# A change to a kernel

A Trainium2 kernel in raw Bass. Each change is traced through the code before it is run; then its result is given, and at the end why.

## The inputs

From the reference program:

~~~python
D_MODEL = 1024
BATCH = 1
SEQ = 1024
DEPTH = 2
CHUNK = 64
Q_BLOCK = 128
HEAD_DIM = 64
EPS = 1e-5
NEG = -1e30
A_HEADS = 4
A_V_DIM = 2 * HEAD_DIM
B_HEADS = 4
B_KV_HEADS = 2
B_GROUP = B_HEADS // B_KV_HEADS
B_WINDOW = 128
B_WIN_CHUNKS = B_WINDOW // CHUNK
C_HEADS = 4
N_ALIBI = A_HEADS + B_HEADS
D_MIX = A_HEADS * A_V_DIM + B_HEADS * HEAD_DIM + C_HEADS * HEAD_DIM
D_FF = 4 * D_MODEL
SPLIT_SIZES = (
    A_HEADS * 2 * HEAD_DIM,
    A_HEADS * 2 * HEAD_DIM,
    A_HEADS * A_V_DIM,
    B_HEADS * HEAD_DIM,
    B_KV_HEADS * HEAD_DIM,
    B_KV_HEADS * HEAD_DIM,
    C_HEADS * HEAD_DIM,
    C_HEADS * HEAD_DIM,
    C_HEADS * HEAD_DIM,
    C_HEADS,
)
D_IN = sum(SPLIT_SIZES)
kernel_name = "hybrid_diff_swa_sink_fox_block"
_drawn_inputs = setup_inputs
def setup_inputs(seed: int = 0) -> dict:
    key = jax.random.key(seed)
    ks = jax.random.split(key, 13)
    nrm = jax.random.normal
    f32 = jnp.float32
    x = nrm(ks[0], (BATCH, SEQ, D_MODEL), f32)
    w_in = nrm(ks[1], (DEPTH, D_MODEL, D_IN), f32) * D_MODEL ** -0.5
    a_lambda = 0.1 * nrm(ks[2], (DEPTH, 4, HEAD_DIM), f32)
    a_subln = 1.0 + 0.02 * nrm(ks[3], (DEPTH, A_V_DIM), f32)
    b_sinks = 0.5 * nrm(ks[4], (DEPTH, B_HEADS), f32)
    c_fbias = 3.0 + 0.5 * nrm(ks[5], (DEPTH, C_HEADS), f32)
    w_out = nrm(ks[6], (DEPTH, D_MIX, D_MODEL), f32) * D_MIX ** -0.5
    g_mix = 1.0 + 0.02 * nrm(ks[7], (DEPTH, D_MODEL), f32)
    g_mlp = 1.0 + 0.02 * nrm(ks[8], (DEPTH, D_MODEL), f32)
    w_up = nrm(ks[9], (DEPTH, D_MODEL, D_FF), f32) * D_MODEL ** -0.5
    w_down = nrm(ks[10], (DEPTH, D_FF, D_MODEL), f32) * D_FF ** -0.5
    g_final = 1.0 + 0.02 * nrm(ks[11], (D_MODEL,), f32)
    return {"x": x, "w_in": w_in, "a_lambda": a_lambda, "a_subln": a_subln, "b_sinks": b_sinks,
            "c_fbias": c_fbias, "w_out": w_out, "g_mix": g_mix, "g_mlp": g_mlp,
            "w_up": w_up, "w_down": w_down, "g_final": g_final}
def setup_inputs(seed=0):
    import zlib
    import numpy as np
    out = dict(_drawn_inputs(seed))
    spreads = {}
    factors = {'a_subln': 4.618, 'b_sinks': 37.517, 'g_final': 23.147, 'c_fbias': 22.976, 'g_mlp': 4.792}
    for name, (base, spread) in spreads.items():
        noise = np.random.default_rng([zlib.crc32(name.encode()), seed]).standard_normal(out[name].shape)
        drawn = base * np.exp(spread * noise) if base else spread * noise
        out[name] = __import__('jax').numpy.asarray(drawn.astype(out[name].dtype))
    for name, factor in factors.items():
        out[name] = (out[name] * factor).astype(out[name].dtype)
    return out
~~~

## The kernel

This version passes the check below. Parts that the changes do not touch are left out, as marked.

~~~python
import math
from contextlib import ExitStack
import numpy as np
import concourse.bass as bass
from concourse import mybir
F32 = mybir.dt.float32
F32R = mybir.dt.float32r
ALU = mybir.AluOpType
ACT = mybir.ActivationFunctionType
AX = mybir.AxisListType
P = 128
BANK = 512
# ... lines 13 to 31 left out
def hybrid_encoder(nc, x, w_in, a_lambda, a_subln, b_sinks, c_fbias, w_out, g_mix, g_mlp,
                   w_up, w_down, g_final, out):
    _, S, D = x.shape
# ... lines 35 to 75 left out
    NP = (F // P - NPLAIN) // 2
# ... lines 77 to 150 left out
    for t in range(NT):
# ... lines 152 to 154 left out
        for k, (n, s) in enumerate(now):
            if s.turns_v is not None:
                continue
# ... lines 158 to 212 left out
    PROD = 7
    P1, P5, P6, P2, P7, P3, P4 = range(PROD)
    T1, T2, T3, T4 = range(4)
    C11, C22, C12, C21 = range(4)
    assert NPLAIN == 2 and NP == 15
    KEPT = [P5, P7, P1, P2, P3, P6, P4]
    KORD = [0, 2, 4, 6, 1, 3, 5, 7]
    PHASES = [((P1, 0), (P7, 0)), ((P5, 0), (P6, 0)), ((P3, 0), (P2, 0)),
              ((P1, 1), (P7, 1)), ((P5, 1), (P6, 1)), ((P3, 1), (P2, 1)), ((P4, 0), (P4, 1))]
# ... lines 222 to 232 left out
    for g in range(STEPS):
        SUMS_AT.append(sums)
        u = 2 * g
        wanted = {(P1, P7): [("A11", ("split", u)), ("A21", ("split", u + 1))],
                  (P5, P6): [("A22", ("sum", sums)), ("A21", ("split", u)), ("A11", ("kept", u + 1))],
                  (P3, P2): [("S2", ("split", u)), ("A12", ("split", u + 1))],
                  (P4, P4): [("A22", ("split", u)), ("A22b", ("split", u + 1))]}[kinds(g)]
        mine = {}
        for name, spent in wanted:
            if kinds(g) == (P4, P4):
# ... lines 243 to 249 left out
        sums += {(P1, P7): 1, (P5, P6): 2, (P3, P2): 1, (P4, P4): 0}[kinds(g)]
# ... lines 251 to 258 left out
    with ExitStack() as ctx:
# ... lines 260 to 305 left out
        a_hi, a_lo, t_hi, t_lo, t_raw, c_block, c_pair, s_sum, t2_tile = [], [], [], [], [], [], [], [], []
        for l in range(DEPTH):
# ... lines 308 to 317 left out
            c_block.append([c_rows[:, b, H:S] for b in range(4)])
            c_pair.append(c_rows[:, 0:2, H:S])
            s_sum.append([place(f"s_sum{l}_{b}", [P, NC // 2, P], c_at + 32 * KB + 4 * KB * b + 2 * KB) for b in range(3)])
# ... lines 321 to 428 left out
        a_summed = sem("a_summed")
        a_hi_done = sem("a_hi_done")
        a_split = sem("a_split")
# ... lines 432 to 438 left out
        c_stored = {b: sem(f"c_stored{b}") for b in (C11, C22, C21)}
        t13_made = sem("t13_made")
        t2_made = sem("t2_made")
        t4_made = sem("t4_made")
        t13_stored = sem("t13_stored")
        t2_stored = sem("t2_stored")
        t4_stored = sem("t4_stored")
        v_loaded = sem("v_loaded")
        v_made = sem("v_made")
        v_stored = sem("v_stored")
        b_loaded = [sem(f"b_loaded{j}") for j in range(8)]
        b_hi_done = sem("b_hi_done")
        b_split = sem("b_split")
        d_loaded = [sem(f"d_loaded{t}") for t in range(4)]
        d_summed = sem("d_summed")
        d_hi_done = sem("d_hi_done")
        d_split = sem("d_split")
        d_kept = [sem(f"d_kept{m}") for m in range(4)]
        unit_done = sem("unit_done")
        d_added = sem("d_added")
        far_made = sem("far_made")
        block = ctx.enter_context(nc.Block())
        def w_dram(matrix, l):
            return matrix[l].rearrange("(c p) n -> p c n", p=P)
        def w_slot(l, done):
            return (DONE * l + done) % 2
        def bank_of(l, half):
            return (NHALF * l + half.index) % 2
        def pair_bank(n, which):
            if n % 2 == 0:
                return ps[2][:, 0:BANK] if which == "Z" else ps[3][:, 0:BANK] if which == "X" else ps[3][:, BANK:2 * BANK]
            return ps[1][:, 0:BANK] if which == "Z" else ps[0][:, 0:BANK] if which == "X" else ps[0][:, BANK:2 * BANK]
# ... lines 471 to 477 stand in the diff
            if (n, i) == (0, P4):
                return
            if (n, i) == (1, P4):
                engine.wait_ge(ring_stored[1], 32 * (l + 1))
            elif n:
                engine.wait_ge(product, products(l, n - 1, i))
            elif i == P3:
                engine.wait_ge(ring_stored[0], 32 * (l + 1))
            elif i in (P1, P2):
                engine.wait_ge(slab_done, DONE * l + FFN_DONE + NPLAIN - 1)
            elif i in (P6, P7):
                engine.wait_ge(slab_done, DONE * l + FFN_DONE + NPLAIN)
        def a_source(l, i):
            first, second = slice(0, P), slice(P, 2 * P)
            return {P1: a_raw[:, 0, :, first], P2: a_raw[:, 1, :, first], P4: a_raw[:, 1, :, second],
                    P5: s_sum[l][0][:], P6: s_sum[l][1][:], P7: s_sum[l][2][:], P3: s_sum[l][0][:]}[i]
        def raw_of(g, side):
            name = {P1: "A11", P7: "A21", P5: "A21", P6: "A11", P3: "S2", P2: "A12", P4: "A22b" if side else "A22"}[kinds(g)[side]]
            return LOAD_OF[g][name]
        def loaded_count(l, t, nth):
            return 16 * (TILE_LOADS[t] * l + nth + 1)
        def region_of(l, f):
            return (l + f) % 2
        def out_index(g, side):
            return 2 * g + side if g < STEPS - 4 else 2 * (STEPS - 4) + g - (STEPS - 4)
        def at_slab(half):
            return slice(half.side * BANK, (half.side + 1) * BANK)
        @block.sync
        def _(sp):
# ... lines 507 to 517 left out
            for l in range(DEPTH):
# ... lines 519 to 538 left out
                        sp.wait_ge(cum_ready, l + 1)
                        sp.dma_start(cum_saved[l].rearrange("(h s) -> h s", h=CH), cum[P - CH:P]).then_inc(cum_stored, 16)
                wo = w_dram(w_out, l)
                def load_out(k):
                    load(l, OUT + k if k < 4 else OUT + k + 1, halves_of(wo[:, :, k * P:(k + 1) * P]))
                def restore(c):
                    sp.wait_ge(turned, NHALF * l + mix_ready[c])
                    sp.dma_start(xt[:, c], x_saved[:, c]).then_inc(x_back[c], 16)
                for k in range(3):
                    load_out(k)
                for c in range(LATE):
                    restore(c)
                load_out(3)
                c0 = chunk_of(LATE)
                load(l, EXTRA, [(w_raw[:, NPARTIAL * i:NPARTIAL * (i + 1)].rearrange("p a n -> p (a n)"),
                                 wo[:, c0 + i, 0:NPARTIAL * P]) for i in range(2)])
                load_out(4)
                restore(6)
                load_out(5)
                load_out(6)
                restore(7)
                load_out(7)
                up = w_dram(w_up, l).rearrange("p c (m n) -> m p c n", n=P)
                up_pair = w_up[l].rearrange("(h c p) n -> h p c n", p=P, h=2)
                down = w_down[l].rearrange("(g c p) (m n) -> g m p c n", p=P, c=NC, n=P)
                def load_a(n, h):
                    if n == 0:
                        sp.wait_ge(ss_done, 2 * l + 1)
                        sp.wait_ge(last_done, NPARTIAL * (l + 1))
                        if l:
# ... lines 569 to 576 stand in the diff
                    sp.wait_ge(u_squared, (NPLAIN + 4 * NP) * l + m + 1)
                    for dst, at in ((kept(P2 if m else P1, -1), 0), (kept(P3, -1) if m else plain_saved, H)):
                        sp.dma_start(dst, ring[m][:, at:at + H]).then_inc(ring_stored[m], 16)
                def kept(i, n):
                    return b_saved[KEPT.index(i), (n + 1) // 2, :, (n + 1) % 2]
                def store_block(n, b):
                    sp.wait_ge(u_squared, (NPLAIN + 4 * NP) * l + NPLAIN + 4 * n + b + 1)
                    sp.dma_start(kept({C11: P1, C22: P3, C21: P2}[b], n), c_block[l][b]).then_inc(c_stored[b], 16)
                both_t = b_saved[0:2].rearrange("i d p n s -> d n p i s")
                far_t = far[:].rearrange("p (i s) -> p i s", i=2)
                def store_t13(n):
                    sp.wait_ge(t13_made, NP * l + n + 1)
                    sp.dma_start(both_t[(n + 1) // 2, (n + 1) % 2], far_t).then_inc(t13_stored, 16)
                def store_t2(n):
                    sp.wait_ge(t2_made, NP * l + n + 1)
                    sp.dma_start(kept(P6, n), t2_tile[l][:]).then_inc(t2_stored, 16)
                def store_t4(n):
                    sp.wait_ge(t4_made, NP * l + n + 1)
                    sp.dma_start(kept(P4, n), t4_tile(l, n)).then_inc(t4_stored, 16)
                def load_plain(p, n):
                    sp.wait_ge(t13_stored, 16 * (NP * l + n))
                    if 4 * l + p:
                        sp.wait_ge(v_stored, 16 * (4 * l + p))
                    for m in range(NPLAIN):
                        sp.wait_ge(ring_stored[m], 32 * (l + 1))
                    first = kept((P1, P3, P3, P2)[p], -1)
                    second = (plain_saved, plain_saved, kept(P5, -1), kept(P6, -1))[p]
                    for src, at in ((first, 0), (second, H)):
                        sp.dma_start(far[:, at:at + H], src).then_inc(v_loaded, 16)
                def store_plain(p):
                    sp.wait_ge(v_made, 4 * l + p + 1)
                    sp.dma_start(kept((P5, P7, P6, P4)[p], -1), far[:, 0:H]).then_inc(v_stored, 16)
                down = w_down[l].rearrange("(n t p) d -> t p n d", p=P, t=2)
                def load_d(g, name):
                    t, nth, last = LOAD_OF[g][name]
                    f, m = g // 4, g % 4
                    if last is None:
                        if t == 0:
                            sp.wait_ge(product, products(l, NP - 1, P5))
                        elif t < 3:
                            sp.wait_ge(a_split, products(l, NP - 1, P4))
                        else:
                            sp.wait_ge(c_added, 4 * NP * (l + 1))
                    else:
                        how, at, before = last
                        if how == "sum":
                            sp.wait_ge(d_summed, NSUMS * l + at + 1)
                        else:
                            sp.wait_ge(d_split, UNITS * l + at + 1)
                        if how == "kept":
                            sp.wait_ge(d_kept[before % 4], 16 * (2 * l + (before // 4 >= 3) + 1))
                    group = PHASES[f][1 if name == "A22b" else 0][1]
                    if name == "S2":
                        sp.wait_ge(d_kept[m], 16 * (2 * l + group + 1))
                        src = s_saved[l, group, m]
                    else:
                        half, col = int(name[2]) - 1, (2 * m + int(name[1]) - 1) * P
                        src = down[half, :, NC * group:NC * (group + 1), col:col + P]
                    sp.dma_start(d_raw[t][:], src).then_inc(d_loaded[t], 16)
# ... lines 636 to 640 left out
                def load_b(f, j):
# ... lines 642 to 645 left out
                    if f == 0:
                        sp.wait_ge(product, products(l, NP - 1, (P5, P6, P7, P4)[j // 2]))
                    elif f == 1:
                        sp.wait_ge(product, products(l, NP - 1, P4))
                        if j == 0:
                            sp.wait_ge(c_stored[C11], 16 * NP * (l + 1))
                            sp.wait_ge(t13_made, NP * (l + 1))
                            sp.wait_ge(t4_stored, 16 * (NP * (l + 1) - 1))
                        elif j == 1:
                            sp.wait_ge(c_stored[C22], 16 * NP * (l + 1))
                            sp.wait_ge(t2_made, NP * (l + 1))
                        elif j == 2:
                            sp.wait_ge(t4_stored, 16 * NP * (l + 1))
                        elif j == 3:
                            sp.wait_ge(t2_stored, 16 * NP * (l + 1))
                            sp.wait_ge(c_stored[C21], 16 * NP * (l + 1))
                    else:
                        sp.wait_ge(unit_done, UNITS * l + 8 * (f - 2) + 6 + side + 1)
                    stored = {P1: c_stored[C11], P3: c_stored[C22], P2: c_stored[C21], P5: t13_stored, P7: t13_stored,
                              P6: t2_stored, P4: t4_stored}[i]
                    sp.wait_ge(stored, 16 * (NP * l + 2 * d + 1))
                    if d == 0:
                        if i in (P1, P2, P3):
                            sp.wait_ge(ring_stored[0 if i == P1 else 1], 32 * (l + 1))
                        else:
                            sp.wait_ge(v_stored, 64 * (l + 1))
                    at = 2 * j
                    sp.dma_start(b_raw[region_of(l, f)][:, at:at + 2], b_saved[KEPT.index(i), d]).then_inc(b_loaded[j], 16)
                for m in range(min(3, NPLAIN)):
                    load(l, FFN_LOAD + m, halves_of(up[m]))
                load_a(0, 0)
# ... lines 677 to 696 stand in the diff
                        store_plain(n - 2)
                    store_block(n, C11)
                    store_block(n, C22)
                load_d(0, "A21")
                store_t13(NP - 2)
                store_block(NP - 2, C21)
                store_t2(NP - 2)
                store_t4(NP - 2)
                load_b(0, 0)
                load_d(0, "A11")
# ... lines 707 to 721 stand in the diff
                load_b(1, 0)
                load_b(1, 1)
                for g in range(STEPS):
                    f, m = g // 4, g % 4
                    if f + 1 < NPH and m < 3:
                        load_b(f + 1, 2 * m + 2)
                        load_b(f + 1, 2 * m + 3)
                    if g + 1 < STEPS and kinds(g + 1) == (P5, P6):
                        keep_s2(g + 1)
                    if g + 2 < STEPS:
                        for name in LOAD_OF[g + 2]:
                            load_d(g + 2, name)
                    if f + 2 < NPH and m == 3:
                        load_b(f + 2, 0)
                        load_b(f + 2, 1)
            for i in range(4):
                w = D // 4
                sp.wait_ge(rows_done, sum(1 for c in range(2 * i + 2) if c not in BY_ACT))
                if any(c in BY_ACT for c in range(2 * i + 2)):
                    sp.wait_ge(rows_scaled, sum(1 for c in range(2 * i + 2) if c in BY_ACT))
                sp.dma_start(out_rows[:, :, i * w:(i + 1) * w], rows[:, :, i * w:(i + 1) * w]).then_inc(out_done, 16)
            sp.wait_ge(out_done, 4 * 16)
        @block.gpsimd
        def _(pool):
            pool.memset(par_raw[:], 0.0).then_inc(setup_pool, 1)
            pool.memset(ident_raw[:], 0.0).then_inc(setup_pool, 1)
            pool.memset(causal_raw[:], 0.0).then_inc(setup_pool, 1)
            pool.iota(far[:], [[-1, S]], base=S - P, channel_multiplier=1,
                      allow_small_or_imprecise_dtypes=True).then_inc(setup_pool, 1)
            pool.iota(near[:], [[-1, 2 * P]], base=P, channel_multiplier=1,
# ... lines 752 to 811 left out
        def _(act):
# ... lines 813 to 866 left out
            act.drain()
            A.activation(rms_col[:], row_sq[:], ACT.Sqrt, bias=eps[:, 0:1], scale=1.0 / D).then_inc(rms_done, 1)
            for l in range(DEPTH):
# ... lines 870 to 895 left out
                act.drain()
                A.activation(g_tmp, g_tmp, ACT.Exp, scale=-1.0)
                act.drain()
# ... lines 899 to 969 left out
                    if s.step in SCALE_AT and s.first:
                        rms_of_heads(*SCALE_AT[s.step])
                if slots[-1].summed is not None:
                    finish_o(slots[-1].summed)
                finish_o(NT - 1)
                rms_of_heads(3, 4)
                for half in MIX_LAST:
                    half_high(half)
                h_hi = wide_hi[there]
                for f, c in enumerate(OFIN):
                    act.wait_ge(evacuated, EVACS * l + IN + NPARTIAL + f + 1)
                    prepare(2 * l, f, c, h_hi, 2 * NC * l + NC + c)
                    if c in (4, 5):
                        split_load(l, OUT + c + 3)
                    if c >= 6:
                        split_load(l, FFN_LOAD + c - 6)
                def scale_t(c):
                    A.activation(t_raw[l][:, T3, c], xt[:, c, H:S], ACT.Copy,
                                 scale=param[:, 2 * NC * l + NC + c:2 * NC * l + NC + c + 1]).then_inc(t_scaled, 1)
                def t_high(i):
                    act.wait_ge(t_made, 8 * l + 4 + (T1, T3, T2, T4).index(i) + 1)
                    A.activation(t_hi[l][:, i], t_raw[l][:, i], ACT.Copy).then_inc(t_hi_done, 1)
                def square_ring(m):
                    act.wait_ge(evacuated, EVACS * l + FFN_EVAC + m + 1)
                    A.activation(ring[m % 2][:], ring[m % 2][:], ACT.Square).then_inc(u_squared, 1)
                def square_block(n, b):
                    act.wait_ge(c_added, 4 * (NP * l + n) + b + 1)
                    A.activation(c_block[l][b], c_block[l][b], ACT.Square).then_inc(u_squared, 1)
                def copy_out(n, i):
# ... lines 999 to 1005 stand in the diff
                    A.activation(c_block[l][b], pair_bank(n, bank), ACT.Copy, scale=sign).then_inc(c_copied, 1)
                def a_high(n, i):
                    free_slot(act, l, n, i)
                    if i in (P1, P2, P4):
                        act.wait_ge(a_loaded[0 if i == P1 else 1], 16 * (NP * l + n + 1))
                    else:
                        act.wait_ge(a_summed, 4 * (NP * l + n) + (P5, P6, P7, P3).index(i) + 1)
                    A.activation(a_slot(l, n, i)[0][:], a_source(l, i), ACT.Copy).then_inc(a_hi_done, 1)
                def d_high(u):
                    g, side = u // 2, u % 2
                    i = kinds(g)[side]
                    t, nth, _ = raw_of(g, side)
                    if u < 3:
                        act.wait_ge(product, products(l, NP - 1, (P6, P4, P7)[u]))
                    else:
                        act.wait_ge(unit_done, UNITS * l + u - 2)
                    if i in (P5, P6, P7, P3):
                        act.wait_ge(d_summed, NSUMS * l + SUMS_AT[g] + (2 if i == P6 else 1))
                    else:
                        act.wait_ge(d_loaded[t], loaded_count(l, t, nth))
                    A.activation(d_hi[u % 3][:], d_raw[t][:], ACT.Copy).then_inc(d_hi_done, 1)
                def b_high(f, j):
                    r = region_of(l, f)
                    act.wait_ge(b_loaded[j], 16 * (NPH * l + f + 1))
                    A.activation(b_hi[r][:, 2 * j:2 * j + 2], b_raw[r][:, 2 * j:2 * j + 2], ACT.Copy).then_inc(b_hi_done, 1)
                def finish(k):
                    c = KORD[k]
                    act.wait_ge(d_added, OUTS * l + (2 * (STEPS - 8) + 2 * (c // 2) + 2 if k < NC // 2
                                                     else 2 * (STEPS - 4) + c // 2 + 1))
                    if k == 0:
                        act.wait_ge(unit_done, UNITS * l + UNITS - 8)
                        act.wait_ge(d_split, UNITS * l + UNITS - 8)
                    if l + 1 < DEPTH:
                        A.activation(wide_hi[there][:, c], xt[:, c], ACT.Copy,
                                     scale=param[:, 2 * NC * (l + 1) + c:2 * NC * (l + 1) + c + 1]).then_inc(h_hi_done, 1)
                    act.wait_ge(sq_added, NC * (2 * l + 1) + k)
                    A.activation(sq_one[:], xt[:, c], ACT.Square).then_inc(squared, 1)
                    if l + 1 < DEPTH:
                        spill(c)
                        return
                    A.activation(y_rows[c][:], xt[:, c], ACT.Copy,
                                 scale=param[:, 2 * DEPTH * NC + c:2 * DEPTH * NC + c + 1]).then_inc(y_ready, 1)
                for c in range(NC // 2):
                    scale_t(c)
                root_mean_square(2 * l)
                a_high(0, P1)
                t_high(T1)
                rms_to_rows(2 * l + 1)
                t_high(T2)
                t_high(T3)
                a_high(0, P5)
# ... lines 1057 to 1078 stand in the diff
                        copy_out(n, P1)
                    a_high(n + 1, P1)
                    copy_out(n, P5)
                    copy_out(n, P6)
                    a_high(n + 1, P5)
                    a_high(n + 1, P6)
                    square_block(n, C11)
                    a_high(n + 1, P2)
                    a_high(n + 1, P7)
                    square_block(n, C22)
                    a_high(n + 1, P3)
                    square_block(n, C12)
                    a_high(n + 1, P4)
                    square_block(n, C21)
                copy_out(NP - 1, P1)
                copy_out(NP - 1, P5)
                copy_out(NP - 1, P6)
                d_high(0)
                b_high(0, 0)
                b_high(0, 1)
                square_block(NP - 1, C11)
                b_high(0, 2)
                b_high(0, 3)
                square_block(NP - 1, C22)
                d_high(1)
                square_block(NP - 1, C12)
                b_high(0, 4)
                b_high(0, 5)
                square_block(NP - 1, C21)
                b_high(0, 6)
                b_high(0, 7)
                for g in range(STEPS):
# ... lines 1111 to 1117 left out
                    if f + 1 < NPH:
                        b_high(f + 1, 2 * m + 1)
                        continue
# ... lines 1121 to 1136 left out
        def _(dve):
# ... lines 1138 to 1149 left out
            V.drain()
# ... lines 1151 to 1159 left out
            V.drain()
# ... lines 1161 to 1195 left out
            V.drain()
            for l in range(DEPTH):
# ... lines 1198 to 1235 left out
                V.drain()
                V.tensor_tensor(g_tmp, g_tmp, g_in, ALU.subtract)
                V.drain()
# ... lines 1239 to 1244 left out
                def lambdas():
                    dve.wait_ge(setup_act, 1)
                    for n in range(DEPTH):
# ... lines 1248 to 1250 left out
                        V.drain()
                        V.tensor_scalar(neg_lam[:, n:n + 1], neg_lam[:, n:n + 1], -lam_init, None, ALU.add)
                    V.drain()
                def biased_max(t, ph):
# ... lines 1255 to 1282 left out
                    V.drain()
# ... lines 1284 to 1292 left out
                def combine(t):
# ... lines 1294 to 1298 left out
                    V.drain()
                    V.tensor_scalar(lam_ratio[:, c:c + 1], inv_sum[:, c + 1:c + 2], a_sum[:, n * NQ + i:n * NQ + i + 1],
                                    neg_lam[:, l:l + 1], ALU.mult, ALU.mult)
                    V.drain()
# ... lines 1303 to 1305 left out
                def invert_sums(t):
                    c = (2 * t) % 8
                    dve.wait_ge(exp_done, 2 * NT * l + 2 * t + 2)
                    if ORDER[t // NQ][0] == "B":
                        V.tensor_tensor(row_sum[:, c:c + 2], row_sum[:, c:c + 2], sink_exp[:, c:c + 2], ALU.add)
                        V.drain()
# ... lines 1312 to 1348 left out
                def variances(n0, n1):
# ... lines 1350 to 1353 left out
                    V.drain()
# ... lines 1355 to 1404 left out
                V.drain()
# ... lines 1406 to 1426 left out
                def make_t(k):
# ... lines 1428 to 1434 left out
                    V.drain()
# ... lines 1436 to 1443 left out
                    V.drain()
                    for c in pair:
                        t = V.scalar_tensor_tensor(out=raw[:, T4, c], in0=xt[:, c + 4, 0:H], scalar=gain[:, c + 4:c + 5],
# ... lines 1447 to 1450 left out
                    V.tensor_tensor(t_lo[l][:, i], t_raw[l][:, i], t_hi[l][:, i].bitcast(F32), ALU.subtract).then_inc(t_split, 1)
                def hidden(m):
                    dve.wait_ge(slab_done, DONE * l + FFN_DONE + m + 1)
                    V.scalar_tensor_tensor(out=ring[m][:], in0=ps[m % 2][:], scalar=0.0, in1=inv_rms[:], op0=ALU.max,
                                           op1=ALU.mult).then_inc(evacuated, 1)
                def sum_a(n, k):
                    a11, a12 = a_raw[:, 0, :, 0:P], a_raw[:, 1, :, 0:P]
                    a21, a22 = a_raw[:, 0, :, P:2 * P], a_raw[:, 1, :, P:2 * P]
                    s1, s2, s3 = [t[:] for t in s_sum[l]]
                    out, x, y, op = [(s1, a21, a22, ALU.add), (s2, s1, a11, ALU.subtract), (s3, a11, a21, ALU.subtract),
                                     (s1, s2, a12, ALU.subtract)][k]
                    if k == 0:
                        for h in range(2):
                            dve.wait_ge(a_loaded[h], 16 * (NP * l + n + 1))
                        if n == 0:
                            dve.wait_ge(h_spent, l + 1)
                    V.tensor_tensor(out, x, y, op).then_inc(a_summed, 1)
                def a_low(n, i):
                    dve.wait_ge(a_hi_done, products(l, n, i))
                    hi, lo = a_slot(l, n, i)
                    V.tensor_tensor(lo[:], a_source(l, i), hi[:].bitcast(F32), ALU.subtract).then_inc(a_split, 1)
                def add_block(n, b):
                    i, bank, copies, op = {C11: (P2, "Y", 1, ALU.add), C22: (P7, "X", 2, ALU.add), C12: (P3, "Z", 3, ALU.subtract)}[b]
                    dve.wait_ge(c_copied, 3 * (NP * l + n) + copies)
                    dve.wait_ge(product, products(l, n, i))
                    V.tensor_tensor(c_block[l][b], c_block[l][b], pair_bank(n, bank), op).then_inc(c_read, 1)
                def rectify(n, b):
                    rms = inv_rms[:, H * (b in (C12, C22)):H * (b in (C12, C22)) + H]
                    src = c_block[l][b]
                    if b == C21:
# ... lines 1481 to 1486 stand in the diff
                far_t = far[:].rearrange("p (i s) -> p i s", i=2)
                def squared_blocks(n, b):
                    return (NPLAIN + 4 * NP) * l + NPLAIN + 4 * n + b + 1
                def make_t13(n):
                    dve.wait_ge(u_squared, squared_blocks(n, C12))
                    if NP * l + n:
                        dve.wait_ge(t13_stored, 16 * (NP * l + n))
                    pieces = 4 * l + min(max(n - 1, 0), 4)
                    if pieces:
                        dve.wait_ge(v_stored, 16 * pieces)
                    if n == 0:
                        dve.wait_ge(product, products(l, 0, P4))
                    V.tensor_tensor(far_t, c_pair[l], c_block[l][C12].unsqueeze(1).to_broadcast([P, 2, H]),
                                    ALU.subtract).then_inc(t13_made, 1)
                def make_t2(n):
                    if NP * l + n:
                        dve.wait_ge(t2_stored, 16 * (NP * l + n))
                    V.drain()
# ... lines 1505 to 1510 stand in the diff
                    dve.wait_ge(v_loaded, 32 * (4 * l + p + 1))
                    V.tensor_tensor(far_t[:, 0], far_t[:, 0], far_t[:, 1], ALU.add if p == 2 else ALU.subtract).then_inc(v_made, 1)
                def d_sums(g):
                    def have(name):
                        t, nth, _ = LOAD_OF[g][name]
                        dve.wait_ge(d_loaded[t], loaded_count(l, t, nth))
                        return d_raw[t][:]
                    if kinds(g) == (P1, P7):
                        a11, a21 = have("A11"), have("A21")
                        V.tensor_tensor(a21, a11, a21, ALU.subtract).then_inc(d_summed, 1)
                    elif kinds(g) == (P5, P6):
                        a22, a21 = have("A22"), have("A21")
                        V.tensor_tensor(a21, a21, a22, ALU.add).then_inc(d_summed, 1)
                        a11 = have("A11")
                        V.drain()
                        V.tensor_tensor(a11, a21, a11, ALU.subtract).then_inc(d_summed, 1)
                    elif kinds(g) == (P3, P2):
                        s2, a12 = have("S2"), have("A12")
                        V.tensor_tensor(s2, s2, a12, ALU.subtract).then_inc(d_summed, 1)
                def d_low(u):
                    t, _, _ = raw_of(u // 2, u % 2)
                    dve.wait_ge(d_hi_done, UNITS * l + u + 1)
                    V.tensor_tensor(d_lo[u % 3][:], d_raw[t][:], d_hi[u % 3][:].bitcast(F32), ALU.subtract).then_inc(d_split, 1)
                def b_low(f, j):
                    r, at = region_of(l, f), slice(2 * j, 2 * j + 2)
                    dve.wait_ge(b_hi_done, 8 * NPH * l + 8 * f + j + 1)
                    V.tensor_tensor(b_lo[r][:, at], b_raw[r][:, at], b_hi[r][:, at].bitcast(F32), ALU.subtract).then_inc(b_split, 1)
                def d_add(g, side):
                    i, m = kinds(g)[side], g % 4
                    if i == P4 and side == 0:
# ... lines 1541 to 1547 left out
                    V.drain()
                    if i == P1:
# ... lines 1550 to 1552 left out
                    elif i == P7:
                        e = lower.rearrange("p (t s) -> p t s", t=2)
                        e = V.tensor_tensor(e, e, two, ALU.add)
                    elif i == P5:
                        e = V.tensor_tensor(second, second, two, ALU.subtract)
                    elif i == P6:
                        V.tensor_tensor(lower[:, 0:H], lower[:, 0:H], bank, ALU.add)
                        e = V.tensor_tensor(second, second, two, ALU.add)
                    elif i == P3:
                        e = V.tensor_tensor(upper[:, H:S], upper[:, H:S], bank, ALU.subtract)
                    elif i == P2:
                        e = V.tensor_tensor(upper[:, 0:H], upper[:, 0:H], bank, ALU.add)
                    else:
                        e = V.tensor_tensor(lower[:, 0:H], lower[:, 0:H], bank, ALU.add)
                    e.then_inc(d_added, 1)
                make_t(0)
                invert_rms(2 * l + 1)
                a_low(0, P1)
                make_t(1)
                V.drain()
                dve.wait_ge(rms_out, 2 * l + 2)
                t_low(T1)
                sum_a(0, 0)
                V.drain()
                sum_a(0, 1)
                a_low(0, P5)
                t_low(T2)
                a_low(0, P6)
                a_low(0, P2)
                hidden(0)
                sum_a(0, 2)
                t_low(T3)
                a_low(0, P7)
# ... lines 1586 to 1628 stand in the diff
                    V.drain()
                    if ahead:
                        sum_a(n + 1, 3)
                    rectify(n, C11)
                    if ahead:
                        a_low(n + 1, P6)
                        a_low(n + 1, P2)
                    add_block(n, C22)
                    V.drain()
                    rectify(n, C22)
                    if 2 <= n < 6:
                        make_plain_t(n - 2)
                    if ahead:
                        a_low(n + 1, P7)
                    else:
                        d_low(0)
                        for j in range(4):
                            b_low(0, j)
                        d_sums(0)
                    add_block(n, C12)
                    V.drain()
                    rectify(n, C12)
                    if ahead:
                        a_low(n + 1, P3)
                    else:
                        d_low(1)
                        b_low(0, 4)
                        b_low(0, 5)
                    rectify(n, C21)
                    if ahead:
                        a_low(n + 1, P4)
                make_t13(NP - 1)
                make_t2(NP - 1)
                make_t4(NP - 1)
# ... lines 1663 to 1668 left out
                for g in range(STEPS):
# ... lines 1670 to 1680 left out
                    if f + 1 < NPH:
                        b_low(f + 1, 2 * m + 1)
                        continue
                    for k in ((0, 1), (2, 3, 4), (5,), (6,))[m]:
                        next_low(k)
                    if m == 1 and l + 1 < DEPTH:
                        dve.wait_ge(far_made, l + 1)
                        V.scalar_tensor_tensor(out=far[:], in0=far[:], scalar=-1.0, in1=far[:], op0=ALU.mult, op1=ALU.min)
                        V.drain()
# ... lines 1690 to 1693 left out
                V.drain()
# ... lines 1695 to 1701 left out
            V.drain()
            for c in range(NC):
                if c in BY_ACT:
                    continue
# ... lines 1706 to 1709 left out
        def _(pe):
# ... lines 1711 to 1743 left out
            for l in range(DEPTH):
# ... lines 1745 to 1810 left out
                def dense(pieces):
                    for s, c in pieces:
                        if s < IN:
# ... lines 1814 to 1820 left out
                            continue
# ... lines 1822 to 1941 left out
                for f, k in enumerate(OFIN):
                    if f < 2:
                        continue
# ... lines 1945 to 1949 left out
                    if k < NPARTIAL:
# ... lines 1951 to 1954 left out
                        continue
# ... lines 1956 to 1982 left out
                def pair(n):
# ... lines 1984 to 1992 left out
                    multiply(n, P1, "X", f_hi[:, lower, first], f_lo[:, lower, first], True)
                    if n == 0:
                        pe.wait_ge(t_split, 4 * l + 1)
                    multiply(n, P5, "Z", tt_hi[:, T1], tt_lo[:, T1], True)
# ... lines 1997 to 1999 left out
                    multiply(n, P6, "X", tt_hi[:, T2], tt_lo[:, T2], False)
                    multiply(n, P2, "Y", f_hi[:, upper, first], f_lo[:, upper, first], True)
# ... lines 2002 to 2004 left out
                    multiply(n, P7, "X", tt_hi[:, T3], tt_lo[:, T3], False)
                    multiply(n, P3, "Z", f_hi[:, upper, second], f_lo[:, upper, second], False)
# ... lines 2007 to 2009 left out
                    multiply(n, P4, "X", tt_hi[:, T4], tt_lo[:, T4], False)
# ... lines 2011 to 2072 left out
~~~

## The check

Each version is built for the chip and then run in the instruction-level simulator with its race detector on. The run must end, and the outputs must be finite and agree with the reference within bounds. A version can fail by a data race, a semaphore race, a deadlock, NaN or inf, wrong values, a read of memory that it has not written, or a refusal by the build. The simulator fills memory that was never written with NaN and refuses most reads of bytes that still belong to an earlier tile.

## Change 1, to the kernel above

~~~diff
--- before.py
+++ after.py
@@ -471,7 +471,9 @@
         def products(l, n, i):
             return PROD * (NP * l + n) + i + 1
         def t4_tile(l, n):
-            return s_sum[l][0][:].rearrange("p c m -> p (c m)") if n == NP - 2 else c_block[l][C12]
+            if n == NP - 2:
+                return s_sum[l][0][:].rearrange("p c m -> p (c m)")
+            return c_block[l][C12 if n == NP - 1 else C21]
         def a_slot(l, n, i):
             return (far_hi, far_lo) if (n, i) == (0, P4) else (a_hi[l][i], a_lo[l][i])
         def free_slot(engine, l, n, i):
@@ -569,8 +571,8 @@
                             sp.wait_ge(a_split, products(l - 1, NP - 1, P4))
                     else:
                         sp.wait_ge(a_split, products(l, n - 1, P6 if h == 0 else P4))
-                        if (n, h) == (1, 0):
-                            sp.wait_ge(a_summed, 4 * NP * l + 3)
+                        if h == 0 and n <= 2:
+                            sp.wait_ge(a_summed, 4 * (NP * l + n - 1) + 3)
                     at = (NPLAIN + 2 * n) * P
                     sp.dma_start(a_raw[:, h], up_pair[h, :, :, at:at + 2 * P]).then_inc(a_loaded[h], 16)
                 def store_ring(m):
@@ -677,20 +679,25 @@
                 load_a(0, 1)
                 store_ring(0)
                 load_a(1, 0)
-                for n in range(NP - 1):
-                    load_a(n + 1, 1)
-                    if n == 0:
-                        store_ring(1)
-                        store_block(0, C11)
-                        store_block(0, C22)
+                load_a(1, 1)
+                store_ring(1)
+                store_block(0, C11)
+                store_block(0, C22)
+                for n in range(1, NP - 1):
+                    if n == 1:
+                        store_t13(0)
+                        store_block(0, C21)
+                        store_t2(0)
                         load_a(2, 0)
-                        continue
-                    store_t13(n - 1)
-                    store_block(n - 1, C21)
-                    store_t2(n - 1)
-                    store_t4(n - 1)
+                        load_a(2, 1)
+                    else:
+                        load_a(n + 1, 1)
+                        store_t13(n - 1)
+                        store_block(n - 1, C21)
+                        store_t2(n - 1)
                     if 2 <= n < 6:
                         load_plain(n - 2, n)
+                    store_t4(n - 1)
                     if n + 2 < NP:
                         load_a(n + 2, 0)
                     if 2 <= n < 6:
@@ -707,15 +714,15 @@
                 load_b(0, 1)
                 load_b(0, 2)
                 load_b(0, 3)
-                store_block(NP - 1, C11)
                 load_b(0, 4)
                 load_b(0, 5)
                 load_d(1, "A11")
+                store_block(NP - 1, C11)
                 store_block(NP - 1, C22)
                 load_b(0, 6)
                 load_b(0, 7)
+                load_d(1, "A21")
                 store_t13(NP - 1)
-                load_d(1, "A21")
                 store_block(NP - 1, C21)
                 store_t2(NP - 1)
                 store_t4(NP - 1)
@@ -999,7 +1006,8 @@
                     b, bank, sign = {P1: (C11, "X", 1.0), P5: (C22, "Z", -1.0), P6: (C12, "X", 1.0)}[i]
                     act.wait_ge(product, products(l, n, i))
                     if NP * l + n:
-                        act.wait_ge(t4_stored if b == C12 else c_stored[b], 16 * (NP * l + n))
+                        if b != C12:
+                            act.wait_ge(c_stored[b], 16 * (NP * l + n))
                         act.wait_ge(t2_made if b == C22 else t13_made, NP * l + n)
                     if n == 0:
                         act.wait_ge(slab_done, DONE * l + FFN_DONE + NPLAIN)
@@ -1057,22 +1065,23 @@
                 a_high(0, P6)
                 a_high(0, P2)
                 copy_out(0, P1)
+                t_high(T4)
                 square_ring(0)
                 a_high(0, P7)
                 copy_out(0, P5)
                 copy_out(0, P6)
-                t_high(T4)
                 a_high(0, P3)
                 a_high(0, P4)
+                a_high(1, P1)
                 square_ring(1)
-                a_high(1, P1)
+                a_high(1, P5)
                 square_block(0, C11)
+                a_high(1, P6)
                 square_block(0, C22)
                 square_block(0, C12)
-                a_high(1, P5)
                 square_block(0, C21)
                 copy_out(1, P1)
-                for i in (P6, P2, P7, P3, P4):
+                for i in (P2, P7, P3, P4):
                     a_high(1, i)
                 for n in range(1, NP - 1):
                     if n > 1:
@@ -1481,6 +1490,7 @@
                         dve.wait_ge(product, products(l, n, P4))
                         if NP * l + n:
                             dve.wait_ge(c_stored[C21], 16 * (NP * l + n))
+                            dve.wait_ge(t4_stored, 16 * (NP * l + n) - 16 * (n == NP - 1))
                         src = pair_bank(n, "X")
                     V.scalar_tensor_tensor(out=c_block[l][b], in0=src, scalar=0.0, in1=rms, op0=ALU.max,
                                            op1=ALU.mult).then_inc(c_added, 1)
@@ -1505,6 +1515,8 @@
                     V.tensor_tensor(t2_tile[l][:], c_block[l][C22], far[:, 0:H], ALU.add).then_inc(t2_made, 1)
                 def make_t4(n):
                     dve.wait_ge(u_squared, squared_blocks(n, C21))
+                    if n < NP - 2:
+                        dve.wait_ge(c_stored[C21], 16 * (NP * l + n + 1))
                     V.drain()
                     V.tensor_tensor(t4_tile(l, n), c_block[l][C21], t2_tile[l][:], ALU.subtract).then_inc(t4_made, 1)
                 def make_plain_t(p):
@@ -1586,43 +1598,44 @@
                 V.drain()
                 sum_a(0, 3)
                 a_low(0, P3)
+                a_low(0, P4)
                 t_low(T4)
                 add_block(0, C11)
                 add_block(0, C22)
-                a_low(0, P4)
                 hidden(1)
                 a_low(1, P1)
+                sum_a(1, 0)
                 V.drain()
+                sum_a(1, 1)
                 rectify(0, C11)
+                a_low(1, P5)
                 rectify(0, C22)
                 add_block(0, C12)
                 V.drain()
                 rectify(0, C12)
-                sum_a(1, 0)
-                V.drain()
-                sum_a(1, 1)
-                a_low(1, P5)
                 rectify(0, C21)
                 make_t13(0)
+                a_low(1, P6)
+                a_low(1, P2)
                 make_t2(0)
-                make_t4(0)
                 sum_a(1, 2)
                 V.drain()
                 sum_a(1, 3)
-                for i in (P6, P2, P7, P3, P4):
-                    a_low(1, i)
+                a_low(1, P7)
+                a_low(1, P3)
+                a_low(1, P4)
                 for n in range(1, NP):
                     ahead = n + 1 < NP
                     if n > 1:
                         make_t13(n - 1)
                         make_t2(n - 1)
-                        make_t4(n - 1)
                     if ahead:
                         a_low(n + 1, P1)
                         sum_a(n + 1, 0)
                         V.drain()
                         sum_a(n + 1, 1)
                         a_low(n + 1, P5)
+                    make_t4(n - 1)
                     add_block(n, C11)
                     if ahead:
                         sum_a(n + 1, 2)
~~~

### Trace

1. Hunks in order.
- `t4_tile`: T4 of pairs below NP-2 = 13 moves from `c_block[C12]` to `c_block[C21]`. Pair 13 stays in `s_sum[l][0]`, pair 14 in C12.
- `load_a`: the `a_summed` wait covers h = 0 for n = 1 and 2.
- SP start and loop: `load_a(2,0)` and `load_a(2,1)` move, and `store_t4(n-1)` goes after `load_plain`.
- SP tail: `store_block(NP-1, C11)` is later, `load_d(1,"A21")` earlier.
- `copy_out`: the `t4_stored` wait is removed for C12.
- ACT start: `t_high(T4)`, `a_high(1, ..)` reordered.
- `rectify` of C21: new wait on `t4_stored`, 16 less at n = 14.
- `make_t4`: new wait on `c_stored[C21]` below pair 13.
- DVE start and loop: `a_low(0,P4)`, `sum_a(1,..)`, `make_t4` reordered.

2. T4 in place, l = 0, pair 0. `make_t4(0)` writes C21 over itself. Its readers were `square_block(0,C21)`, closed by `u_squared`, and `store_block(0,C21)`, closed by `c_stored[C21] >= 16`. The T2 operand came from `make_t2(0)` on the same engine, and `V.drain()` stands between. `rectify(1,C21)` then waits `t4_stored >= 16`, so the store of T4(0) has landed before C21 is overwritten. A middle pair, n = 7, has `t4_stored >= 112` after seven stores.

3. Last pairs. `make_t4(12)` uses C21, and `rectify(13,C21)` waits 16*13 = 208, exactly T4(0..12). `make_t4(13)` writes `s_sum[0]`, whose last readers `a_high(14,P3)` and `a_low(14,P3)` are done. `rectify(14,C21)` waits `c_stored[C21] >= 224`, so block 13 is out, and `t4_stored >= 224 - 16 = 208`. T4(13) does not lie in C21, so the bytes are safe. `make_t4(14)` writes C12 after `make_t13(14)` read it on DVE.

4. Does the removed `copy_out` wait leave C12 open? Its remaining reader below pair 14 is `make_t13(n-1)`, covered by `t13_made >= NP*l+n`. At l = 1, n = 0, T4(14) of layer 0 was complete before `load_b(1,2)`, which waits `16*NP*(l+1)`, and ACT has since waited on `b_loaded[2]`. The bytes are safe.

5. `a_raw` at the start. `load_a(2,0)` overwrites A11 and A21. `a_low(1,P6)` now precedes `sum_a(1,2)`, which reads both. The new wait gives 4*1+3 = 7, the third sum of pair 1. For n = 3 the loop has `sum_a(n + 1, 2)` before `a_low(n + 1, P6)`, so `a_split` alone covers it. Half 1 waits for P4, the last reader.

6. Deadlock at the start? DVE `sum_a(1,0)` needs `a_loaded` 32 on both halves. `load_a(1,1)` waits `a_split` 7, given by `a_low(0,P4)`. That needs `a_high(0,P4)`, behind `copy_out(0,P6)`, `t_high(T4)` and `ring_stored[0]`, whose store SP has issued after `square_ring(0)`. `store_ring(1)` needs `hidden(1)`, which precedes `sum_a(1,0)`. `a_low(1,P2)` needs ACT past `copy_out(1,P1)`, which wants `t13_made` 1; `make_t13(0)` stands before it. It also wants `c_stored[C11]` 16, whose store SP reaches after `store_ring(1)`. Both chains move.

7. Deadlock in the loop? At n = 1 SP issues `load_a(2,0)` and `load_a(2,1)` before `store_t4(0)`, and DVE needs both before `make_t4(0)`. At n = 2, `load_a(3,0)` went out in the previous trip and `load_a(3,1)` opens this one. `store_block(1,C21)` precedes `store_t4(1)`, which is what the new `make_t4` wait needs. `load_plain(0,2)` waits `t13_stored` 32, already issued, and `store_plain` comes after the T4 store.

8. Early sums. `sum_a(1,0)` overwrites `s_sum[0]`; its readers for P3 of pair 0 ended with `a_low(0,P3)`, which had waited for the ACT read. The drain after it also separates `add_block(0,C11)` and `add_block(0,C22)` from their `rectify`. `sum_a(1,3)` follows `a_low(1,P5)`. These orders hold.

9. SP tail. `load_b(0,4)` waits on product P7 of pair 14 and not on the delayed C11 store. If `load_d(1,"A21")` uses slot 3, it waits `c_added` 60, which `rectify(14,C21)` gives without any store placed later. The addresses of `d_raw` and `far_lo` are in omitted lines.

10. Counting on `t4_stored`. Step 3 covers bytes; which stores can be in flight together? Before the change, `copy_out(14,P6)` waited `t4_stored >= 16*14 = 224`, that is, T4(13) landed. `store_t4(14)` needs `t4_made` 15, after squares of pair 14, hence after that wait. The old code thereby ordered completion of store 13 before issue of store 14.

11. The new code removes that wait, and the replacement in `rectify(14,C21)` asks only 208. `make_t4(14)` waits on `u_squared` alone. Between the two stores SP waits on `product`, `a_split`, `c_added`, `u_squared`, `t13_made`, `t2_made` and stored counts for phase 0. That phase is P1 and P7, so not `t4_stored`. No printed line closes completion of store 13 before issue of store 14.

12. Does any wait see an intermediate value? After `store_t4(NP - 1)` SP goes to `load_b(1, 0)`: `sp.wait_ge(t4_stored, 16 * (NP * (l + 1) - 1))`, 224 at l = 0. With 208 certain, the remaining 16 can come partly from store 14 while store 13 is unfinished. The Trainium skill's DMA page says completion is not FIFO per issuing engine and that two DMAs in flight sharing one semaphore can satisfy a wait before the first has landed. The same queue is no help. That wait appears to guard the `s_sum[0]` bytes which `load_b(1,0)` overwrites.

13. Other stored counters: `make_t13` and `make_t2` wait for their previous store each pair. `copy_out` does so for C11 and C22, `rectify` for C21. T4 of pairs 0 to 12 is serialized by `rectify`. Only the pair 13/14 boundary is open, once per layer.

14. Weighing: buffers, sums and progress hold as far as printed. The one fault is the wait for 224 (464 in layer 1), which increments of two unordered stores can meet. The values would probably come out right, since store 13 is issued much earlier, but a race detector should object to the semaphore first. Doubt remains over omitted lines and over how the detector treats stores of one queue. The forecast is a semaphore race on `t4_stored`.

Verdict before the run: it fails with a semaphore race (chance of passing: 30 in 100).

### Result

The version passed the check. It also gave the right result on a Trainium2 chip.

## Why change 1 passed

A near version failed with a data race:

~~~text
RaceCondition: Single-core race (core 0)
WRITE(a_raw_95) without proper synchronization with prior op READ(a_raw_95) which is DVE instruction #1100, but this WRITE is only synchronized with DVE instructions through #1099. The current op is SDMA packets on HWDGE queue of SP (qSPDynamicHW) engines 0,1,2,3,4,5,6,7,8,9,10,11,12,13,14,15 (#93 on engine 0).
Prior Instruction I-7938 : DVE TensorTensor out=[dt.float32@s_sum0_2_133_set:[[512, 128], [1, 512]]] in=[dt.float32@a_raw_95_set:[[2048, 128], [256, 4], [1, 128]], dt.float32@a_raw_95_set+128:[[2048, 128], [256, 4], [1, 128]]] op=AluOpType.subtract  update:S[a_summed]++1
[cut]
~~~

From that version to this one:

~~~diff
--- before.py
+++ after.py
@@ -572,6 +572,6 @@
                     else:
                         sp.wait_ge(a_split, products(l, n - 1, P6 if h == 0 else P4))
-                        if (n, h) == (1, 0):
-                            sp.wait_ge(a_summed, 4 * NP * l + 3)
+                        if h == 0 and n <= 2:
+                            sp.wait_ge(a_summed, 4 * (NP * l + n - 1) + 3)
                     at = (NPLAIN + 2 * n) * P
                     sp.dma_start(a_raw[:, h], up_pair[h, :, :, at:at + 2 * P]).then_inc(a_loaded[h], 16)
~~~

The weakest place is the reload of A11 and A21 by `load_a(2, 0)`. DVE now issues `a_low(1, P6)`, `a_low(1, P2)`, `make_t2(0)`, then `sum_a(1, 2)`, and that sum still reads both blocks. The `a_split` wait for P6 of pair 1 therefore no longer covers it. The added wait is `4 * (NP * l + n - 1) + 3`: 7 in layer 0 and 67 in layer 1, in each case the third sum of pair 1.

The near version waited on `a_summed` only for `(n, h) == (1, 0)`. Its message names the DVE subtract #1100, which reads `a_raw` and writes `s_sum0_2`; that is `s3 = a11 - a21`, `sum_a(1, 2)`. The SP write was ordered only through #1099. That is likely `make_t2(0)`, since `store_t2(0)` waits on `t2_made` just before `load_a(2, 0)`.

Before the change, `sum_a(1, 2)` and `sum_a(1, 3)` stood ahead of `a_low(1, P6)`, so `a_split` was enough. For n = 3 and later the loop again puts the sum first. The rule, from code and message, is that a wait on an engine's increment covers none of that engine's work after the increment.

The trace in hindsight. The forecast was wrong. Step 11 fails: "No printed line closes completion of store 13 before issue of store 14". It looked only for waits on `t4_stored` and ignored later DMAs on the same queue.

SP issues `store_t4(NP - 2)` before `load_b(0, 0)`. ACT's `b_high(0, 0)` waits for all of `b_loaded[0]` and precedes `square_block(NP - 1, C21)`. `make_t4(14)` waits for that square, and `store_t4(14)` for `t4_made`. Both transfers span 128 partitions, so 16 engines each. The Trainium skill's DMA page says a semaphore increment lands only after every earlier write from its SDMA engine. A full `b_loaded[0]` thus likely implies that store 13 and its increments have landed, so the 224 in step 12 is not ambiguous. That the checker uses this chain is inferred. Step 12's warning about FIFO concerns a later DMA on fewer engines, or a partial count. Steps 13 and 14 repeat the false finding. Step 5 had closed the real risk correctly.

To carry over. When reads are reordered around the increment that frees a buffer, find the last reader and check that the reload waits for it. Before calling a shared DMA semaphore racy, check whether a full wait on a later DMA on the same queue and over the same SDMA engines orders the earlier one before the next issue.
